# A change to a kernel

A Trainium2 kernel in raw Bass. Each change is traced through the code before it is run; then its result is given, and at the end why.

## The inputs

From the reference program:

~~~python
D_MODEL = 1024
BATCH = 1
SEQ = 256
DEPTH = 2
CHUNK = 64
N_A_LAYERS = max(1, DEPTH // 2)
N_B_LAYERS = DEPTH - N_A_LAYERS
N_HEADS = 16
HEAD_DIM = D_MODEL // N_HEADS
Q_BLOCK = 128
CONV_K = 31
N_EXPERTS = 16
N_GROUPS = 4
EXPERTS_PER_GROUP = N_EXPERTS // N_GROUPS
TOP_K = 2
D_EXPERT = D_MODEL
MOE_BLOCK = 256
ALPHA = (2.0 * DEPTH) ** 0.25
BETA = (8.0 * DEPTH) ** -0.25
LN_EPS = 1e-5
kernel_name = "yoco_conformer_fox_grouped_moe_deepnorm"
_drawn_inputs = setup_inputs
def setup_inputs(seed: int = 0) -> dict:
    key = jax.random.key(seed)
    ks = jax.random.split(key, 32)
    D, H, F, E = D_MODEL, N_HEADS, D_EXPERT, N_EXPERTS
    f32 = jnp.float32
    def nrm(i, shape, scale):
        return jax.random.normal(ks[i], shape, f32) * scale
    w_kvf = jnp.concatenate([
        nrm(20, (D, D), D ** -0.5),
        nrm(21, (D, D), BETA * D ** -0.5),
        nrm(22, (D, H), 0.1 * D ** -0.5)], axis=1)
    return {
        "x": nrm(0, (BATCH, SEQ, D), 1.0),
        "c": nrm(1, (BATCH, D), 1.0),
        "w_ada": nrm(2, (DEPTH, D, 6 * D), 0.1 * D ** -0.5),
        "b_ada": nrm(3, (DEPTH, 6 * D), 0.01),
        "ln_mix_g": 1.0 + nrm(4, (DEPTH, D), 0.02),
        "ln_mix_b": nrm(5, (DEPTH, D), 0.02),
        "ln_ffn_g": 1.0 + nrm(6, (DEPTH, D), 0.02),
        "ln_ffn_b": nrm(7, (DEPTH, D), 0.02),
        "w_pw1": nrm(8, (N_A_LAYERS, D, 2 * D), D ** -0.5),
        "b_pw1": nrm(9, (N_A_LAYERS, 2 * D), 0.01),
        "w_dw": nrm(10, (N_A_LAYERS, CONV_K, 1, D), CONV_K ** -0.5),
        "b_dw": nrm(11, (N_A_LAYERS, D), 0.01),
        "conv_ln_g": 1.0 + nrm(12, (N_A_LAYERS, D), 0.02),
        "conv_ln_b": nrm(13, (N_A_LAYERS, D), 0.02),
        "w_pw2": nrm(14, (N_A_LAYERS, D, D), BETA * D ** -0.5),
        "b_pw2": nrm(15, (N_A_LAYERS, D), 0.01),
        "w_ada_kv": nrm(16, (D, 2 * D), 0.1 * D ** -0.5),
        "b_ada_kv": nrm(17, (2 * D,), 0.01),
        "w_kvf": w_kvf,
        "b_f": 1.0 + 4.0 * jax.random.uniform(ks[23], (H,), f32),
        "w_q": nrm(24, (N_B_LAYERS, D, D), D ** -0.5),
        "w_o": nrm(25, (N_B_LAYERS, D, D), BETA * D ** -0.5),
        "router_w": nrm(26, (D, E), D ** -0.5),
        "router_b": nrm(27, (E,), 0.01),
        "w_gate": nrm(28, (DEPTH, E, D, F), D ** -0.5),
        "w_up": nrm(29, (DEPTH, E, D, F), D ** -0.5),
        "w_down": nrm(30, (DEPTH, E, F, D), BETA * F ** -0.5),
    }
def setup_inputs(seed=0):
    import zlib
    import numpy as np
    out = dict(_drawn_inputs(seed))
    spreads = {}
    factors = {'b_pw1': 3.617, 'conv_ln_g': 3.615, 'b_ada_kv': 4.046}
    for name, (base, spread) in spreads.items():
        noise = np.random.default_rng([zlib.crc32(name.encode()), seed]).standard_normal(out[name].shape)
        drawn = base * np.exp(spread * noise) if base else spread * noise
        out[name] = __import__('jax').numpy.asarray(drawn.astype(out[name].dtype))
    for name, factor in factors.items():
        out[name] = (out[name] * factor).astype(out[name].dtype)
    return out
~~~

## The kernel

This version passes the check below. Parts that the changes do not touch are left out, as marked.

~~~python
# ... lines 1 to 3 stand in the diff
from concourse import mybir
F32 = mybir.dt.float32
I32 = mybir.dt.int32
ALU = mybir.AluOpType
ACT = mybir.ActivationFunctionType
# ... lines 9 to 16 stand in the diff
def trunk_kernel(nc, x, c, w_ada, b_ada, ln_mix_g, ln_mix_b, ln_ffn_g, ln_ffn_b,
                 w_pw1, b_pw1, w_dw, b_dw, conv_ln_g, conv_ln_b, w_pw2, b_pw2,
                 w_ada_kv, b_ada_kv, w_kvf, b_f, w_q, w_o,
                 router_w, router_b, w_gate, w_up, w_down, out):
    DEPTH, E, D, F = w_gate.shape
    SEQ = x.shape[1]
# ... lines 23 to 26 left out
    TT = SEQ // P
    KD = D // P
    KH = KD // 2
    HALF = D // 2
# ... lines 31 to 38 stand in the diff
    SHIFTED = SEQ + 4 * (FOURS - 1)
    ADA_G = 4
# ... lines 41 to 47 left out
    L_MOE0 = L_ADA1_G0 + ADA_G
    L_ADA1_G1 = L_MOE0 + 6 * E
    L_WK = L_ADA1_G1 + ADA_G
    L_WV = L_WK + 2
    L_WQ = L_WV + 2
# ... lines 53 to 61 stand in the diff
        return w.rearrange("(h p k) f -> h p k f", h=2, p=P)
    wide_ada = [[w_ada[l, :, g * 2048:(g + 1) * 2048].rearrange("(p j k) f -> j p k f", j=ADA_G, k=2)
# ... lines 64 to 72 left out
    gate_h = w_gate.rearrange("l e (h p k) f -> (l e) h p k f", h=2, p=P)
    up_h = w_up.rearrange("l e (h p k) f -> (l e) h p k f", h=2, p=P)
    down_h = w_down.rearrange("l e (h p k) f -> (l e) h p k f", h=2, p=P)
    ctx = ExitStack()
    with ctx:
        def sb(name, shape, dt=F32):
# ... lines 79 to 89 stand in the diff
        colv = sb("colv", [P, KD, NROWS])
# ... lines 91 to 96 left out
        ident = sb("ident", [P, P])
        before = sb("before", [P, P])
        upto = sb("upto", [P, P])
# ... lines 100 to 106 stand in the diff
        eps = sb("eps", [P, 1])
# ... lines 108 to 118 left out
        r_w = sb("r_w", [P, TT, E])
# ... lines 120 to 126 stand in the diff
        def part(n, **kw):
# ... lines 128 to 141 stand in the diff
        colrows = part(D)
        brow = part(D)
        SG = part(2 * SEQ, to="p (b t) -> p b t", b=2)
        crstd = part(SEQ)
        taps4 = CV[:, KD - 1, :].rearrange("p (g k m) -> p g k m", g=4, k=KD)
        at[0] = 0
# ... lines 148 to 153 left out
        nfc = part(SEQ)
        hflat = hs[:, :, :].rearrange("p t d -> p (t d)")
        PR = hflat[:, 0:1152].rearrange("p (b n) -> p b n", b=3)
        PRT = hflat[:, 1152:1920].rearrange("p (b n) -> p b n", b=2)
        at[0] = 3 * KD * SEQ
# ... lines 159 to 166 stand in the diff
        c_in = sem("c_in")
# ... lines 168 to 189 left out
        spread_used = sem("spread_used")
        h_ready = sem("h_ready")
# ... lines 192 to 208 left out
        logits_done = sem("logits_done")
# ... lines 210 to 213 left out
        routed = sem("routed")
        G_built = sem("G_built")
        GW_built = sem("GW_built")
        X_summed = sem("X_summed")
# ... lines 218 to 224 stand in the diff
        hhT_copied = sem("hhT_copied")
        GW_turned = sem("GW_turned")
        GWT_copied = sem("GWT_copied")
        down_done = sem("down_done")
        yb_copied = sem("yb_copied")
# ... lines 230 to 271 left out
        SPREADS0 = 10
# ... lines 273 to 287 stand in the diff
            def load_pair(index, w):
# ... lines 289 to 301 stand in the diff
            load_wide(L_ADA0_G1, wide_ada[0][1])
# ... lines 303 to 315 left out
        def _(pool):
# ... lines 317 to 319 left out
            pool.memset(ident[:, :], 0.0).then_inc(consts, 1)
            pool.memset(before[:, :], 1.0).then_inc(consts, 1)
            pool.memset(upto[:, :], 1.0).then_inc(consts, 1)
            pool.memset(cmask[:, :], 0.0).then_inc(consts, 1)
            pool.memset(ones[:, :], 1.0).then_inc(consts, 1)
# ... lines 325 to 332 stand in the diff
            pool.wait_ge(consts, 10)
            pool.affine_select(out=ident[:, :], in_=ident[:, :], compare_op=ALU.not_equal, fill=1.0, base=0,
                               pattern=[[1, P]], channel_multiplier=-1).then_inc(consts, 1)
            pool.affine_select(out=before[:, :], in_=before[:, :], compare_op=ALU.is_gt, fill=0.0, base=0,
                               pattern=[[1, P]], channel_multiplier=-1).then_inc(consts, 1)
            pool.affine_select(out=upto[:, :], in_=upto[:, :], compare_op=ALU.is_ge, fill=0.0, base=0,
                               pattern=[[1, P]], channel_multiplier=-1).then_inc(consts, 1)
# ... lines 340 to 354 left out
            for h in range(2):
                pool.dma_start(wf[:, KH * h:KH * (h + 1), :],
                              w_kvf[HALF * h:HALF * (h + 1), 2 * D:2 * D + HEADS].rearrange("(p k) e -> p k e", p=P)).then_inc(router_in, 16)
# ... lines 358 to 360 left out
            for i, f in enumerate(CONV_PE):
                if i >= 2:
                    pool.wait_ge(shift_used, 4 * (i - 1))
                for q in range(4):
# ... lines 365 to 373 stand in the diff
                for q in range(4):
                    src = w.rearrange("(g q n) -> q g n", g=n, q=4)[q:q + 1]
                    act.dma_start(tile[32 * q:32 * q + 1, :, :], src).then_inc(signal, 16)
            for t in range(TT):
                act.dma_start(xs[:, t, :], x[0, t * P:(t + 1) * P, :]).then_inc(x_in, 16)
# ... lines 379 to 398 left out
            def layer_norm_root():
                act.wait_ge(y_ready, norms[0] // TT + 1)
                for t in range(TT):
                    act.activation(hs[:, t, :], PS[:, 2 * t:2 * t + 2, :].rearrange("p b n -> p (b n)"),
                                   ACT.Copy).then_inc(y_read, 1)
# ... lines 404 to 407 left out
            def moe(l):
# ... lines 409 to 442 stand in the diff
            for f in range(KD):
# ... lines 444 to 510 left out
            for t in range(TT):
                act.wait_ge(x_done, t + 1)
                act.dma_start(out[0, t * P:(t + 1) * P, :], xs[:, t, :]).then_inc(out_done, 16)
            act.wait_ge(out_done, 16 * TT)
# ... lines 515 to 527 stand in the diff
                    ins.then_inc(half_free, owed[0])
                    owed[0] = 0
            def ada_load(index, j, bank):
                arrived(index + j)
                for kk in range(2):
# ... lines 533 to 547 left out
            spreads = [0]
# ... lines 549 to 559 left out
            def spread_mod(tile, v):
                def row(i):
                    q = 2 * (v % 2) + i
                    return 32 * q, tile[32 * q:32 * q + 1, v // 2, :]
                spread_row(row)
# ... lines 565 to 573 stand in the diff
                for b in range(4):
# ... lines 575 to 581 stand in the diff
            def project(index, banks, done=None, chunk_ready=None):
                for h in range(2):
                    arrived(index + h)
                    for kk in range(KH):
# ... lines 586 to 600 left out
            def project_T(index, banks, done):
                for h in range(2):
                    arrived(index + h)
                    for kk in range(KH):
                        k = KH * h + kk
                        for f in range(KD):
                            last = pe.matmul(PS[:, banks + f // 2, (f % 2) * SEQ:(f % 2 + 1) * SEQ],
                                             quarter(index + h, kk, KH)[:, f * P:(f + 1) * P], hT[:, k, :],
                                             start=(k == 0 and f % 2 == 0), stop=(k == KD - 1),
                                             skip_group_check=True)
# ... lines 611 to 624 left out
            def moe(index, l):
# ... lines 626 to 649 left out
                if l == 0:
# ... lines 651 to 767 stand in the diff
                last.then_inc(y_ready, 1)
            n_pe = ctx.enter_context(pe.register("blocks_pe"))
            pe.reg_mov(n_pe, 0)
            pe.wait_ge(consts, CONSTS)
# ... lines 772 to 780 left out
            for q in range(4):
                for s in range(4):
                    of_shift = colv[:, :, s:TAPS:4]
                    last = pe.matmul(PS[32 * s:32 * s + 32, 1, 64 * q:64 * (q + 1)].rearrange("p (k m) -> p k m", k=KD)[:, :, 0:of_shift.shape[2]],
                                     ident[:, 32 * q:32 * q + 32], of_shift, start=True, stop=True,
                                     tile_position=(0, 32 * s), skip_group_check=True)
# ... lines 787 to 952 left out
        def _(dve):
            chain = [0]
            def link(ins):
                chain[0] += 1
                ins.then_inc(dchain, 1)
                dve.wait_ge(dchain, chain[0])
            turned, adas, spreads, norms, ys = [0], [0], [0], [0], [0]
# ... lines 960 to 970 left out
            def spread_banks():
                n = spreads[0]
                dve.wait_ge(spread, n + 1)
                spreads[0] += 1
                b = 4 + 2 * (n % 2)
                return PS[:, b:b + 2, :].rearrange("p b n -> p (b n)")
            def with_row(dst, src, op, done=None):
                row = spread_banks()
                for t in range(TT):
                    last = dve.tensor_tensor(dst[:, t, :], src[:, t, :], row, op)
                    if done is not None:
                        last.then_inc(done, 1)
                if done is not None:
                    return
# ... lines 985 to 994 stand in the diff
            hn = [0]
            def close_sublayer(ada_next=None, done=None):
                ys[0] += 1
                row = spread_banks()
# ... lines 999 to 1029 left out
            def moe(l):
# ... lines 1031 to 1056 left out
                link(dve.tensor_tensor(r_wn[:, :, 0:E], r_w[:, :, :], r_s[:, :].unsqueeze(2).to_broadcast([P, TT, E]), ALU.mult))
                dve.wait_ge(pos_done, l + 1)
                dve.wait_ge(sel_ready, l + 1)
                link(dve.scalar_tensor_tensor(out=r_pos[:, :, 0:E],
# ... lines 1061 to 1068 stand in the diff
                link(dve.tensor_scalar(blocks_i[:, :], r_n[:, :], 1.0, None, ALU.max))
# ... lines 1070 to 1123 stand in the diff
            dve.wait_ge(c_acted, 1)
            dve.tensor_copy(crep[:, :, :], cact[:, :].unsqueeze(2).to_broadcast([P, KD, 32])).then_inc(c_spread, 1)
# ... lines 1126 to 1139 left out
            for step, f, *taps in DVE_STEPS:
# ... lines 1141 to 1146 left out
                first, count = taps
                first = (first,) if isinstance(first, int) else first
                for i in range(count):
                    for fc, j0 in zip(f, first):
# ... lines 1151 to 1155 left out
                        else:
                            dve.wait_ge(dchain, tap_done[fc])
                            ins = dve.scalar_tensor_tensor(out=CV[:, fc, :], in0=U[:, fc, j:j + SEQ],
# ... lines 1159 to 1238 left out
def kernel(**inputs):
# ... lines 1240 to 1245 left out
    for name in _INS:
        a = _np.ascontiguousarray(inputs[name])
        arrays[f"in_{name}_dram"] = a
        args.append(nc.dram_tensor(f"in_{name}_dram", a.shape, _mybir.dt.from_np(a.dtype), kind="ExternalInput").ap())
    shape = arrays["in_x_dram"].shape
    args.append(nc.dram_tensor("out_0_dram", shape, _mybir.dt.float32, kind="ExternalOutput").ap())
# ... lines 1252 to 1254 left out
~~~

## The check

Each version is built for the chip and then run in the instruction-level simulator with its race detector on. The run must end, and the outputs must be finite and agree with the reference within bounds. A version can fail by a data race, a semaphore race, a deadlock, NaN or inf, wrong values, a read of memory that it has not written, or a refusal by the build. The simulator fills memory that was never written with NaN and refuses most reads of bytes that still belong to an earlier tile.

## Change 1, to the kernel above

~~~diff
--- before.py
+++ after.py
@@ -1,3 +1,4 @@
+import collections
 import math
 from contextlib import ExitStack
 import concourse.bass as bass
@@ -9,8 +10,8 @@
 AX = mybir.AxisListType
 P = 128
 BANK = 512
-SLOTS = 32
-STRIPS = 4
+SMALL = 32
+LARGE = 64
 RING = 8
 MASKED = -1e30
 LN_EPS = 1e-5
@@ -31,8 +32,7 @@
     PAD = TAPS - 1
     ALPHA = (2.0 * DEPTH) ** 0.25
     assert (D, F, TT, HD, E, DEPTH) == (1024, 1024, 2, 64, GROUPS * PER, 2)
-    QUART = D // STRIPS
-    assert HALF == BANK and SLOTS * STRIPS == P
+    assert HALF == BANK and LARGE == 2 * SMALL and 2 * LARGE == P
     ROW_BA, ROW_BB, ROW_BDW, ROW_LNG, ROW_LNB = range(TAPS, TAPS + 5)
     NROWS = TAPS + 5
     FOURS = (TAPS + 3) // 4
@@ -53,9 +53,25 @@
     L_ADA1_G2 = L_WQ + 2
     L_WO = L_ADA1_G2 + ADA_G
     L_MOE1 = L_WO + 2
-    UNROLL = 4
-    TURN = 6 * UNROLL
-    assert TURN % RING == 0 and E % UNROLL == 0
+    LOADS = L_MOE1 + 6 * E
+    EXTRA = 0
+    home, earlier, visit, opens = [], [], [], {}
+    waiting, last_in, visits = collections.deque(range(RING)), {}, collections.Counter()
+    for i in range(LOADS):
+        l = next((l for l, first in enumerate((L_MOE0, L_MOE1)) if first <= i < first + 6 * E), None)
+        if l is not None and i == (L_MOE0, L_MOE1)[l] + RING:
+            for s in range(RING, RING + EXTRA):
+                waiting.appendleft(s)
+                opens[i + s - RING] = l
+        if l is None:
+            waiting = collections.deque(s for s in waiting if s < RING)
+        s = waiting.popleft()
+        waiting.append(s)
+        home.append(s)
+        earlier.append(None if i in opens else last_in.get(s))
+        last_in[s] = i
+        visits[s] += 1
+        visit.append(visits[s])
     def halves(w):
         return w.rearrange("(h k p) f -> h p k f", h=2, p=P)
     def long_halves(w):
@@ -79,11 +95,13 @@
             return ctx.enter_context(nc.sbuf_tensor(name, shape, dt))
         def sem(name):
             return ctx.enter_context(nc.semaphore(name))
+        def slot(index):
+            return ring[:, home[index], :] if home[index] < RING else spare
         ring = sb("ring", [P, RING, KH * D])
         xs = sb("xs", [P, TT, D])
         hs = sb("hs", [P, TT, D])
-        hT = sb("hT", [P, KD, SEQ])
-        work = sb("work", [P, 7168])
+        work = sb("work", [P, 7168 + KD * SEQ])
+        hT = work[:, 7168:7168 + KD * SEQ].rearrange("p (k t) -> p k t", k=KD)
         modv = [sb(f"modv{l}", [P, 3, BANK]) for l in range(DEPTH)]
         modkv = sb("modkv", [P, 1, BANK])
         lnrows = sb("lnrows", [P, D])
@@ -100,7 +118,7 @@
         ones = sb("ones", [P, P])
         ones_d = sb("ones_d", [P, P])
         lane = sb("lane", [P, 32])
-        slot1 = sb("slot1", [P, SEQ + SLOTS])
+        slot1 = sb("slot1", [P, SMALL + SEQ + LARGE])
         cmask = sb("cmask", [P, P])
         plus1 = sb("plus1", [P, 3])
         later = sb("later", [P, 2 * GROUPS, PER])
@@ -120,7 +138,7 @@
         r_pos = sb("r_pos", [P, TT, E + 1])
         r_wn = sb("r_wn", [P, TT, E + 1])
         r_s = sb("r_s", [P, TT])
-        r_over = sb("r_over", [1, E, SEQ // SLOTS])
+        r_over = work[0:1, 4900:4900 + E * (SEQ // SMALL)].rearrange("o (e m) -> o e m", e=E)
         r_n = sb("r_n", [1, E])
         blocks_i = sb("blocks_i", [1, E], I32)
         at = [0]
@@ -128,14 +146,16 @@
             a = work[:, at[0]:at[0] + n]
             at[0] += n
             return a.rearrange(kw["to"], **{k: v for k, v in kw.items() if k != "to"}) if kw else a
-        Xg = part(QUART)
-        XT = part(QUART, to="p (c s) -> p c s", c=2)
+        Xg = part(BANK)
+        XT = part(KH * P, to="p (k c) -> p k c", k=KH)
         hh = part(BANK)
-        hhT = part(KH * 2 * SLOTS, to="p (c s) -> p c s", c=KH)
+        hhT = part(KH * P)
         yb = part(BANK)
-        G = part(TT * SLOTS, to="p (t s) -> p t s", t=TT)
-        GW = part(TT * P, to="p (t r s) -> p t r s", t=TT, r=STRIPS)
+        G = part(TT * LARGE, to="p (t s) -> p t s", t=TT)
+        GW = part(TT * P, to="p (t c) -> p t c", t=TT)
         GWT = part(SEQ)
+        assert at[0] <= 7168 + KD * SEQ - EXTRA * KH * D
+        spare = work[:, 7168 + KD * SEQ - KH * D:7168 + KD * SEQ]
         at[0] = 0
         U = part(KD * (SEQ + PAD + 1), to="p (k t) -> p k t", k=KD)
         CV = part(KD * SEQ, to="p (k t) -> p k t", k=KD)
@@ -159,8 +179,9 @@
         ltok, fq, rmax, nmax, rsum, rinv = (part(TT * HEADS, to="p (t h) -> p t h", t=TT) for _ in range(6))
         PS = ctx.enter_context(nc.psum_tensor("PS", [P, 8, BANK], F32))
         B_GATE, B_UP, B_Y, B_M = 4, 5, 6, 7
-        GU_BANK, X_BANK, GWT_BANK, HT_BANK, DOWN_BANK = 4, 5, 6, 7, 4
-        landed = [sem(f"landed{i}") for i in range(RING)]
+        GATE_BANK, UP_BANK, X_BANK, HT_BANK = 4, 5, 6, 7
+        GWT_BANK, DOWN_BANK = GATE_BANK, UP_BANK
+        landed = [sem(f"landed{i}") for i in range(RING + EXTRA)]
         half_free = sem("half_free")
         consts = sem("consts")
         colrows_in = sem("colrows_in")
@@ -218,7 +239,10 @@
         X_copied = sem("X_copied")
         X_turned = sem("X_turned")
         XT_copied = sem("XT_copied")
+        gate_done = sem("gate_done")
+        half_done = sem("half_done")
         gate_up_done = sem("gate_up_done")
+        half_down = sem("half_down")
         sil_ready = sem("sil_ready")
         hh_ready = sem("hh_ready")
         hh_turned = sem("hh_turned")
@@ -273,15 +297,13 @@
         block = ctx.enter_context(nc.Block())
         @block.sync
         def _(sp):
-            def load(index, source, turn=0):
-                if isinstance(turn, int):
-                    if index + 1 > RING:
-                        sp.wait_ge(half_free, index + 1 - RING)
-                else:
-                    sp.wait_ge(half_free, turn + (index + 1 - RING))
-                n = source.shape[-2]
-                sp.dma_start(ring[:, index % RING, :].rearrange("p (k f) -> p k f", k=n),
-                             source).then_inc(landed[index % RING], 16)
+            def load(index, source):
+                if index in opens:
+                    sp.wait_ge(logits_done, opens[index] + 1)
+                elif earlier[index] is not None:
+                    sp.wait_ge(half_free, earlier[index] + 1)
+                sp.dma_start(slot(index).rearrange("p (k f) -> p k f", k=source.shape[1]),
+                             source).then_inc(landed[home[index]], 16)
             def load_wide(index, w):
                 for j in range(ADA_G):
                     load(index + j, w[j])
@@ -289,13 +311,10 @@
                 for h in range(2):
                     load(index + h, w[h])
             def load_experts(index, l):
-                with sp.Fori(0, E // UNROLL) as turn:
-                    for i in range(UNROLL):
-                        e = turn * UNROLL + (l * E + i)
-                        for m, (w, h) in enumerate(((gate_h, 0), (up_h, 0), (gate_h, 1), (up_h, 1),
-                                                    (down_h, 0), (down_h, 1))):
-                            load(index + 6 * i + m,
-                                 w[bass.ds(e, 1), h].rearrange("o p k f -> (o p) k f"), turn * TURN)
+                for e in range(E):
+                    for m, (w, h) in enumerate(((gate_h, 0), (up_h, 0), (gate_h, 1), (up_h, 1),
+                                                (down_h, 0), (down_h, 1))):
+                        load(index + 6 * e + m, w[l * E + e, h])
             sp.dma_start(cact[:, :], c.rearrange("o (p k) -> (o p) k", p=P)).then_inc(c_in, 16)
             load_wide(L_ADA0_G0, wide_ada[0][0])
             load_wide(L_PW1, wide_pw1)
@@ -325,8 +344,8 @@
             pool.memset(ones_d[:, :], 1.0 / D).then_inc(consts, 1)
             pool.memset(plus1[:, :], 1.0).then_inc(consts, 1)
             pool.memset(eps[:, :], LN_EPS).then_inc(consts, 1)
-            slot1i = hflat[:, 0:SEQ + SLOTS].bitcast(I32)
-            pool.iota(slot1i, [[1, SEQ + SLOTS]], base=1 - SLOTS, channel_multiplier=0).then_inc(consts, 1)
+            slot1i = hflat[:, 0:SMALL + SEQ + LARGE].bitcast(I32)
+            pool.iota(slot1i, [[1, SMALL + SEQ + LARGE]], base=1 - SMALL, channel_multiplier=0).then_inc(consts, 1)
             for v in range(PER):
                 last = pool.memset(later[:, :, v:v + 1], float(PER - 1 - v))
             last.then_inc(consts, 1)
@@ -365,9 +384,21 @@
                     last = pool.tensor_tensor(stacks(i)[:, q], lane[:, :].unsqueeze(1).to_broadcast([P, FOURS, 32]),
                                               taps4[:, q, f, :].unsqueeze(2).to_broadcast([P, FOURS, 32]), ALU.mult)
                 last.then_inc(stack_ready, 1)
+            passes = ctx.enter_context(pool.register("passes_pool"))
+            pool.reg_mov(passes, 0)
+            def free_tiles(l):
+                pool.wait_ge(routed, l + 1)
+                with pool.Fori(0, E) as e:
+                    blocks = pool.value_load(blocks_i[0:1, bass.ds(e, 1)], min_val=1, max_val=SEQ // SMALL)
+                    pool.reg_add(passes, passes, (blocks + 1) // 2)
+                    for signal, tiles in ((half_done, 2), (gate_up_done, 2), (half_down, 1), (down_done, 1)):
+                        pool.wait_ge(signal, passes)
+                        pool.sem_inc(half_free, tiles)
+            free_tiles(0)
             pool.wait_ge(spread_used, SPREADS0)
             for r, w in enumerate((ln_mix_g, ln_mix_b, ln_ffn_g, ln_ffn_b)):
                 pool.dma_start(lnrows[32 * r:32 * r + 1, :], w[1:2, :]).then_inc(rows_in[1], 16)
+            free_tiles(1)
         @block.scalar
         def _(act):
             def load_bias(tile, w, n, signal):
@@ -409,34 +440,37 @@
                 act.wait_ge(lmax_ready, l + 1)
                 act.activation(r_ex[:, :, :], r_ex[:, :, :], ACT.Exp).then_inc(lexp_ready, 1)
                 def take_x(n):
-                    act.wait_ge(X_summed, n)
-                    act.activation(Xg, PS[:, X_BANK, 0:QUART], ACT.Copy).then_inc(X_copied, 1)
-                def gate(n):
-                    act.wait_ge(gate_up_done, n)
-                    act.activation(hh[64:P, :], PS[0:64, GU_BANK, :], ACT.Silu).then_inc(sil_ready, 1)
-                def take_result(n):
+                    act.wait_ge(X_summed, n + l)
+                    act.activation(Xg, PS[:, X_BANK, :], ACT.Copy).then_inc(X_copied, 1)
+                def large():
+                    n = act.snap(n_act) + 1
+                    act.wait_ge(gate_done, n)
+                    act.activation(hh, PS[:, GATE_BANK, :], ACT.Silu).then_inc(sil_ready, 1)
+                    take_x(n + 1)
                     act.wait_ge(hh_turned, n)
-                    act.activation(hhT.rearrange("p c s -> p (c s)"), PS[:, HT_BANK, 0:KH * 2 * SLOTS],
-                                   ACT.Copy).then_inc(hhT_copied, 1)
+                    act.activation(hhT, PS[:, HT_BANK, :], ACT.Copy).then_inc(hhT_copied, 1)
                     act.wait_ge(down_done, n)
                     act.activation(yb, PS[:, DOWN_BANK, :], ACT.Copy).then_inc(yb_copied, 1)
+                    act.reg_add(n_act, n_act, 1)
+                def small():
+                    n = act.snap(n_act) + 1
+                    act.wait_ge(gate_up_done, n)
+                    act.activation(hh[64:P, :], PS[0:64, GATE_BANK, :], ACT.Silu).then_inc(sil_ready, 1)
+                    take_x(n + 1)
+                    act.wait_ge(hh_turned, n)
+                    act.activation(hhT[:, 0:KH * LARGE], PS[:, HT_BANK, 0:KH * LARGE], ACT.Copy).then_inc(hhT_copied, 1)
+                    act.wait_ge(down_done, n)
+                    act.activation(yb, PS[:, DOWN_BANK, :], ACT.Copy).then_inc(yb_copied, 1)
+                    act.reg_add(n_act, n_act, 1)
                 act.wait_ge(routed, l + 1)
                 take_x(act.snap(n_act) + 1)
                 with act.Fori(0, E) as e:
-                    blocks = act.value_load(blocks_i[0:1, bass.ds(e, 1)], min_val=1, max_val=SEQ // SLOTS)
+                    blocks = act.value_load(blocks_i[0:1, bass.ds(e, 1)], min_val=1, max_val=SEQ // SMALL)
                     with act.If(blocks > 1):
-                        with act.Fori(0, blocks - 1):
-                            n = act.snap(n_act) + 1
-                            gate(n)
-                            take_x(n + 1)
-                            take_result(n)
-                            act.reg_add(n_act, n_act, 1)
-                    n = act.snap(n_act) + 1
-                    gate(n)
-                    with act.If(e < E - 1):
-                        take_x(n + 1)
-                    take_result(n)
-                    act.reg_add(n_act, n_act, 1)
+                        with act.Fori(0, blocks // 2):
+                            large()
+                    with act.If(blocks % 2 > 0):
+                        small()
             n_act = ctx.enter_context(act.register("blocks_act"))
             act.reg_mov(n_act, 0)
             copy_hT()
@@ -515,13 +549,9 @@
         @block.tensor
         def _(pe):
             def quarter(index, k, n):
-                return ring[:, index % RING, :].rearrange("p (k f) -> p k f", k=n)[:, k, :]
-            def arrived(index, turn=None):
-                rounds = index // RING
-                if turn is None:
-                    pe.wait_ge(landed[index % RING], 16 * (rounds + 1))
-                else:
-                    pe.wait_ge(landed[index % RING], turn * (16 * TURN // RING) + 16 * (rounds + 1))
+                return slot(index).rearrange("p (k f) -> p k f", k=n)[:, k, :]
+            def arrived(index):
+                pe.wait_ge(landed[home[index]], 16 * visit[index])
             owed = [0]
             def behind(ins):
                 if owed[0]:
@@ -565,9 +595,6 @@
             def spread_ln(r):
                 spread_row(lambda i: (32 * r, lnrows[32 * r:32 * r + 1, i * BANK:(i + 1) * BANK]))
             hs_turned = [0]
-            hs_by_chunk = hs[:, :, :].rearrange("s t (h p k) -> s t h k p", h=2, k=KH)
-            def hs_chunk(t, h, k):
-                return hs_by_chunk[:, t, h, k, :]
             def turn_h():
                 n = hs_turned[0]
                 pe.wait_ge(h_ready, 2 * n + 2)
@@ -575,7 +602,7 @@
                     for k in (2 * b, 2 * b + 1):
                         for t in range(TT):
                             last = pe.transpose(PS[:, b, (k % 2) * SEQ + t * P:(k % 2) * SEQ + (t + 1) * P],
-                                                hs_chunk(t, k // KH, k % KH), ident[:, :])
+                                                hs[:, t, k * P:(k + 1) * P], ident[:, :])
                     last.then_inc(h_turned, 1)
                 hs_turned[0] += 1
                 pe.wait_ge(hT_copied, 4 * (n + 1))
@@ -651,117 +678,124 @@
                     zero_sums()
                     pe.wait_ge(ada_added, 5)
                 def sum_x(n):
-                    pe.wait_ge(G_built, n)
+                    pe.wait_ge(G_built, n + l)
                     for t in range(TT):
-                        for q in range(STRIPS):
-                            chunks = hs_by_chunk[:, t, q // 2, 2 * (q % 2):2 * (q % 2) + 2, :]
-                            last = pe.matmul(PS[SLOTS * q:SLOTS * (q + 1), X_BANK, 0:QUART], G[:, t, :],
-                                             chunks, start=(t == 0),
-                                             stop=(t == TT - 1), tile_position=(0, SLOTS * q),
-                                             skip_group_check=True)
+                        for h in range(2):
+                            last = pe.matmul(PS[LARGE * h:LARGE * (h + 1), X_BANK, :], G[:, t, :],
+                                             hs[:, t, h * HALF:(h + 1) * HALF], start=(t == 0), stop=(t == TT - 1),
+                                             tile_position=(0, LARGE * h), skip_group_check=True)
                     last.then_inc(X_summed, 1)
                 def turn_x(n):
-                    pe.wait_ge(X_copied, n)
-                    for cc in range(2):
-                        last = pe.transpose(PS[:, X_BANK, QUART + cc * P:QUART + (cc + 1) * P],
-                                            Xg[:, cc * P:(cc + 1) * P], ident[:, :])
+                    pe.wait_ge(X_copied, n + l)
+                    for kk in range(KH):
+                        last = pe.transpose(PS[:, X_BANK, kk * P:(kk + 1) * P], Xg[:, kk * P:(kk + 1) * P], ident[:, :])
                     last.then_inc(X_turned, 1)
-                def gate_up(n, load, turn, frees):
-                    pe.wait_ge(XT_copied, n)
-                    for h in range(2):
-                        arrived(load + 2 * h, turn)
-                        arrived(load + 2 * h + 1, turn)
-                        for kk in range(KH):
-                            q, cc = 2 * h + kk // 2, kk % 2
-                            for strip in range(STRIPS):
-                                half = strip % 2
-                                last = pe.matmul(PS[SLOTS * strip:SLOTS * (strip + 1), GU_BANK, :],
-                                                 XT[:, cc, SLOTS * q:SLOTS * (q + 1)],
-                                                 quarter(load + 2 * h + strip // 2, kk, KH)[:, half * BANK:(half + 1) * BANK],
-                                                 start=(h == 0 and kk == 0), stop=(h == 1 and kk == KH - 1),
-                                                 tile_position=(0, SLOTS * strip), skip_group_check=True)
-                        if h == 0 and frees:
-                            last.then_inc(half_free, 2)
-                    last.then_inc(gate_up_done, 1)
-                def turn_gw_await_hh(n, frees):
+                def turn_gw(n):
                     pe.wait_ge(GW_built, n)
                     for t in range(TT):
-                        if t == TT - 1:
-                            pe.wait_ge(hh_ready, n)
-                        last = pe.transpose(PS[:, GWT_BANK, t * P:(t + 1) * P],
-                                            GW[:, t, :, :].rearrange("p r s -> p (r s)"), ident[:, :])
-                        if frees and t == 0:
-                            last.then_inc(half_free, 2)
+                        last = pe.transpose(PS[:, GWT_BANK, t * P:(t + 1) * P], GW[:, t, :], ident[:, :])
                     last.then_inc(GW_turned, 1)
-                def turn_hh(n):
+                def combine(n):
+                    pe.wait_ge(yb_copied, n + l + 1)
+                    pe.wait_ge(GWT_copied, n + l + 1)
+                    for t in range(TT):
+                        for h in range(2):
+                            pe.matmul(PS[:, 2 * t + h, :], GWT[LARGE * h:LARGE * (h + 1), t * P:(t + 1) * P],
+                                      yb[LARGE * h:LARGE * (h + 1), :], start=False, stop=False,
+                                      skip_group_check=True)
+                def columns(tile, k, half):
+                    return quarter(tile, k, KH)[:, half * BANK:(half + 1) * BANK]
+                def large(load):
+                    n = pe.snap(n_pe) + 1
+                    def product(tile, h, bank, signal):
+                        arrived(tile)
+                        for kk in range(KH):
+                            for half in range(2):
+                                last = pe.matmul(PS[LARGE * half:LARGE * (half + 1), bank, :],
+                                                 XT[:, kk, LARGE * h:LARGE * (h + 1)], columns(tile, kk, half),
+                                                 start=(h == 0 and kk == 0), stop=(h == 1 and kk == KH - 1),
+                                                 tile_position=(0, LARGE * half), skip_group_check=True)
+                        if signal is not None:
+                            last.then_inc(signal, 1)
+                    pe.wait_ge(XT_copied, n + l)
+                    product(load, 0, GATE_BANK, None)
+                    combine(n - 1)
+                    product(load + 1, 0, UP_BANK, half_done)
+                    product(load + 2, 1, GATE_BANK, gate_done)
+                    product(load + 3, 1, UP_BANK, gate_up_done)
+                    sum_x(n + 1)
+                    pe.wait_ge(hh_ready, n)
                     for cc in range(KH):
-                        last = pe.transpose(PS[:, HT_BANK, cc * 2 * SLOTS:(cc + 1) * 2 * SLOTS],
+                        last = pe.transpose(PS[:, HT_BANK, cc * P:(cc + 1) * P],
+                                            hh.rearrange("s (p k) -> s k p", k=KH)[:, cc, :], ident[:, :])
+                    last.then_inc(hh_turned, 1)
+                    turn_gw(n)
+                    turn_x(n + 1)
+                    pe.wait_ge(hhT_copied, n)
+                    for h in range(2):
+                        arrived(load + 4 + h)
+                        for kk in range(KH):
+                            for half in range(2):
+                                last = pe.matmul(PS[LARGE * half:LARGE * (half + 1), DOWN_BANK, :],
+                                                 hhT[:, kk * P + LARGE * h:kk * P + LARGE * (h + 1)],
+                                                 columns(load + 4 + h, kk, half),
+                                                 start=(h == 0 and kk == 0), stop=(h == 1 and kk == KH - 1),
+                                                 tile_position=(0, LARGE * half), skip_group_check=True)
+                        last.then_inc((half_down, down_done)[h], 1)
+                    pe.wait_ge(GWT_copied, n + l + 1)
+                    pe.reg_add(n_pe, n_pe, 1)
+                def small(load):
+                    n = pe.snap(n_pe) + 1
+                    pe.wait_ge(XT_copied, n + l)
+                    for h in range(2):
+                        arrived(load + 2 * h)
+                        arrived(load + 2 * h + 1)
+                        for kk in range(KH):
+                            for strip in range(4):
+                                last = pe.matmul(PS[SMALL * strip:SMALL * (strip + 1), GATE_BANK, :],
+                                                 XT[:, kk, LARGE * h:LARGE * h + SMALL],
+                                                 columns(load + 2 * h + strip // 2, kk, strip % 2),
+                                                 start=(h == 0 and kk == 0), stop=(h == 1 and kk == KH - 1),
+                                                 tile_position=(0, SMALL * strip), skip_group_check=True)
+                                if h == 1 and kk == strip == 0:
+                                    last.then_inc(gate_done, 1)
+                        last.then_inc((half_done, gate_up_done)[h], 1)
+                        if h == 0:
+                            combine(n - 1)
+                    sum_x(n + 1)
+                    pe.wait_ge(hh_ready, n)
+                    turn_gw(n)
+                    for cc in range(KH):
+                        last = pe.transpose(PS[:, HT_BANK, cc * LARGE:(cc + 1) * LARGE],
                                             hh[64:P, :].rearrange("s (p k) -> s k p", k=KH)[:, cc, :], ident[64:P, 64:P])
                     last.then_inc(hh_turned, 1)
-                def down(n, load, turn, frees):
+                    turn_x(n + 1)
                     pe.wait_ge(hhT_copied, n)
                     for h in range(2):
-                        arrived(load + 4 + h, turn)
+                        arrived(load + 4 + h)
                         for kk in range(KH):
                             for half in range(2):
                                 strip = 2 * half + kk % 2
-                                last = pe.matmul(PS[SLOTS * strip:SLOTS * (strip + 1), DOWN_BANK, :],
-                                                 hhT[:, kk, SLOTS * h:SLOTS * (h + 1)],
-                                                 quarter(load + 4 + h, kk, KH)[:, half * BANK:(half + 1) * BANK],
+                                last = pe.matmul(PS[SMALL * strip:SMALL * (strip + 1), DOWN_BANK, :],
+                                                 hhT[:, kk * LARGE + SMALL * h:kk * LARGE + SMALL * (h + 1)],
+                                                 columns(load + 4 + h, kk, half),
                                                  start=(h == 0 and kk < 2), stop=(h == 1 and kk >= KH - 2),
-                                                 tile_position=(0, SLOTS * strip), skip_group_check=True)
-                        if h == 0 and frees:
-                            last.then_inc(half_free, 1)
-                    last.then_inc(down_done, 1)
-                def combine(n, frees):
-                    pe.wait_ge(yb_copied, n)
-                    pe.wait_ge(GWT_copied, n)
-                    for t in range(TT):
-                        for q in range(2):
-                            last = pe.matmul(PS[:, 2 * t + q, :],
-                                             GWT[64 * q:64 * (q + 1), t * P:(t + 1) * P],
-                                             yb[64 * q:64 * (q + 1), :], start=False, stop=False,
-                                             skip_group_check=True)
-                            if frees and t == q == 0:
-                                last.then_inc(half_free, 1)
-                def expert(load, turn, blocks, closes_turn):
-                    with pe.If(blocks > 1):
-                        with pe.Fori(0, blocks - 1):
-                            n = pe.snap(n_pe) + 1
-                            gate_up(n, load, turn, False)
-                            sum_x(n + 1)
-                            turn_gw_await_hh(n, False)
-                            turn_hh(n)
-                            turn_x(n + 1)
-                            down(n, load, turn, False)
-                            combine(n, False)
-                            pe.reg_add(n_pe, n_pe, 1)
-                    n = pe.snap(n_pe) + 1
-                    gate_up(n, load, turn, True)
-                    if closes_turn:
-                        with pe.If(turn < E // UNROLL - 1):
-                            sum_x(n + 1)
-                    else:
-                        sum_x(n + 1)
-                    turn_gw_await_hh(n, True)
-                    turn_hh(n)
-                    if closes_turn:
-                        with pe.If(turn < E // UNROLL - 1):
-                            turn_x(n + 1)
-                    else:
-                        turn_x(n + 1)
-                    down(n, load, turn, True)
-                    combine(n, True)
+                                                 tile_position=(0, SMALL * strip), skip_group_check=True)
+                        last.then_inc((half_down, down_done)[h], 1)
+                    pe.wait_ge(GWT_copied, n + l + 1)
                     pe.reg_add(n_pe, n_pe, 1)
                 pe.wait_ge(routed, l + 1)
                 first = pe.snap(n_pe) + 1
                 sum_x(first)
                 turn_x(first)
-                with nc.Fori(0, E // UNROLL, engines=bass.OrderedEngineSet([pe.engine]), hint_back_edge=True) as turn:
-                    for i in range(UNROLL):
-                        blocks = pe.value_load(blocks_i[0:1, bass.ds(turn * UNROLL + i, 1)], min_val=1,
-                                               max_val=SEQ // SLOTS)
-                        expert(index + 6 * i, turn, blocks, i == UNROLL - 1)
+                for e in range(E):
+                    blocks = pe.value_load(blocks_i[0:1, e:e + 1], min_val=1, max_val=SEQ // SMALL)
+                    with pe.If(blocks > 1):
+                        with pe.Fori(0, blocks // 2):
+                            large(index + 6 * e)
+                    with pe.If(blocks % 2 > 0):
+                        small(index + 6 * e)
+                combine(pe.snap(n_pe))
                 for b in range(4):
                     last = pe.matmul(PS[:, b, 0:1], ident[0:1, 1:2].to_broadcast([1, P]), hs[0:1, 0, 0:1],
                                      start=False, stop=True, skip_group_check=True)
@@ -985,10 +1019,18 @@
                 last.then_inc(spread_used, 1)
                 dve.wait_ge(spread_used, spreads[0])
             def modulate():
-                with_row(hs, xs, ALU.mult)
+                def by_chunk(a):
+                    return a.rearrange("s (h p k) -> s h k p", h=2, k=KH)
+                def chunks(t):
+                    return hs[:, t, :].rearrange("s (h k p) -> s h k p", h=2, k=KH)
                 row = spread_banks()
                 for t in range(TT):
-                    dve.tensor_tensor(hs[:, t, :], hs[:, t, :], row, ALU.add).then_inc(h_ready, 1)
+                    last = dve.tensor_tensor(chunks(t), by_chunk(xs[:, t, :]), by_chunk(row), ALU.mult)
+                last.then_inc(spread_used, 1)
+                dve.wait_ge(spread_used, spreads[0])
+                row = spread_banks()
+                for t in range(TT):
+                    dve.tensor_tensor(chunks(t), chunks(t), by_chunk(row), ALU.add).then_inc(h_ready, 1)
                 hn[0] += 2
                 dve.wait_ge(h_ready, hn[0])
                 dve.sem_inc(spread_used, 1)
@@ -1061,8 +1103,8 @@
                                               in0=PS[:, B_UP, 0:TT * E].rearrange("p (t e) -> p t e", t=TT),
                                               scalar=1.0, in1=r_sel[:, :, :], op0=ALU.add, op1=ALU.mult))
                 cnt = PS[0:1, B_M, 0:E]
-                NB = SEQ // SLOTS
-                limits = slot1[0:1, SLOTS - 1:SLOTS - 1 + SEQ].rearrange("o (m s) -> o m s", s=SLOTS)[:, :, 0]
+                NB = SEQ // SMALL
+                limits = slot1[0:1, SMALL - 1:SMALL - 1 + SEQ].rearrange("o (m s) -> o m s", s=SMALL)[:, :, 0]
                 link(dve.tensor_tensor(r_over[:, :, :], cnt.unsqueeze(2).to_broadcast([1, E, NB]),
                                        limits.unsqueeze(1).to_broadcast([1, E, NB]), ALU.is_gt))
                 link(dve.tensor_reduce(r_n[:, :], r_over[:, :, :], AX.X, ALU.add))
@@ -1070,54 +1112,64 @@
                 dve.sem_inc(routed, 1)
                 if l == 0:
                     add_ada(modv[1], 0, B_Y)
-                def slots_of(end_slot):
-                    return slot1[:, bass.ds(end_slot, SLOTS)]
-                def build_G(e, end_slot):
+                def slots_of(start, n):
+                    return slot1[:, bass.ds(start + SMALL, n)]
+                def build_G(e, start):
                     for t in range(TT):
-                        last = dve.tensor_scalar(G[:, t, :], slots_of(end_slot), r_pos[:, t, bass.ds(e, 1)], None,
+                        last = dve.tensor_scalar(G[:, t, :], slots_of(start, LARGE), r_pos[:, t, bass.ds(e, 1)], None,
                                                  ALU.is_equal)
                     last.then_inc(G_built, 1)
-                def build_GW(e, end_slot):
-                    slots = slots_of(end_slot).unsqueeze(1).to_broadcast([P, STRIPS, SLOTS])
+                def build_GW(e, start, n):
+                    slots = slots_of(start, n).unsqueeze(1).to_broadcast([P, P // n, n])
                     for t in range(TT):
-                        last = dve.tensor_scalar(GW[:, t, :, :], slots, r_pos[:, t, bass.ds(e, 1)],
-                                                 r_wn[:, t, bass.ds(e, 1)], ALU.is_equal, ALU.mult)
+                        last = dve.tensor_scalar(GW[:, t, :].rearrange("p (r s) -> p r s", s=n), slots,
+                                                 r_pos[:, t, bass.ds(e, 1)], r_wn[:, t, bass.ds(e, 1)],
+                                                 ALU.is_equal, ALU.mult)
                     last.then_inc(GW_built, 1)
                 def take_xT(n):
-                    dve.wait_ge(X_turned, n)
-                    dve.tensor_copy(XT.rearrange("p c s -> p (c s)"), PS[:, X_BANK, QUART:2 * QUART]).then_inc(XT_copied, 1)
-                def times_up(n):
-                    dve.wait_ge(sil_ready, n)
-                    dve.tensor_tensor(hh[64:P, :], hh[64:P, :], PS[64:P, GU_BANK, :], ALU.mult).then_inc(hh_ready, 1)
+                    dve.wait_ge(X_turned, n + l)
+                    dve.tensor_copy(XT.rearrange("p k c -> p (k c)"), PS[:, X_BANK, :]).then_inc(XT_copied, 1)
                 def take_weights(n):
                     dve.wait_ge(GW_turned, n)
                     dve.tensor_copy(GWT, PS[:, GWT_BANK, 0:SEQ]).then_inc(GWT_copied, 1)
+                def large(e, start, next_e, next_start):
+                    n = dve.snap(n_dve) + 1
+                    build_GW(e, start, LARGE)
+                    build_G(next_e, next_start)
+                    dve.wait_ge(gate_up_done, n)
+                    dve.wait_ge(sil_ready, n)
+                    dve.tensor_tensor(hh, hh, PS[:, UP_BANK, :], ALU.mult).then_inc(hh_ready, 1)
+                    take_weights(n)
+                    take_xT(n + 1)
+                    dve.reg_add(n_dve, n_dve, 1)
+                def small(e, start):
+                    n = dve.snap(n_dve) + 1
+                    build_GW(e, start, SMALL)
+                    build_G(e + 1, 0)
+                    dve.wait_ge(sil_ready, n)
+                    dve.tensor_tensor(hh[64:P, :], hh[64:P, :], PS[64:P, GATE_BANK, :], ALU.mult).then_inc(hh_ready, 1)
+                    take_weights(n)
+                    take_xT(n + 1)
+                    dve.reg_add(n_dve, n_dve, 1)
+                dve.memset(yb, 0.0).then_inc(yb_copied, 1)
+                dve.memset(GWT, 0.0).then_inc(GWT_copied, 1)
                 dve.wait_ge(routed, l + 1)
-                build_G(0, SLOTS)
-                build_GW(0, SLOTS)
+                build_G(0, 0)
                 take_xT(dve.snap(n_dve) + 1)
                 with dve.Fori(0, E) as e:
-                    blocks = dve.value_load(blocks_i[0:1, bass.ds(e, 1)], min_val=1, max_val=SEQ // SLOTS)
+                    blocks = dve.value_load(blocks_i[0:1, bass.ds(e, 1)], min_val=1, max_val=SEQ // SMALL)
                     with dve.If(blocks > 1):
-                        with dve.Fori(0, blocks - 1) as j:
-                            n = dve.snap(n_dve) + 1
-                            build_G(e, (j + 2) * SLOTS)
-                            times_up(n)
-                            take_weights(n)
-                            take_xT(n + 1)
-                            build_GW(e, (j + 2) * SLOTS)
-                            dve.reg_add(n_dve, n_dve, 1)
-                    n = dve.snap(n_dve) + 1
-                    with dve.If(e < E - 1):
-                        build_G(e + 1, SLOTS)
-                    times_up(n)
-                    take_weights(n)
-                    with dve.If(e < E - 1):
-                        take_xT(n + 1)
-                        build_GW(e + 1, SLOTS)
-                    dve.reg_add(n_dve, n_dve, 1)
+                        with dve.Fori(0, blocks // 2) as j:
+                            dve.reg_add(more, blocks - 2 * j, -2)
+                            dve.reg_mov(more, blocks - 2 * j - 2)
+                            dve.reg_alu(more, more, 1, ALU.min)
+                            more_in = dve.snap(more, min_val=0, max_val=1)
+                            large(e, j * LARGE, e + 1 - more_in, (j + 1) * LARGE * more_in)
+                    with dve.If(blocks % 2 > 0):
+                        small(e, (blocks // 2) * LARGE)
             n_dve = ctx.enter_context(dve.register("blocks_dve"))
             dve.reg_mov(n_dve, 0)
+            more = ctx.enter_context(dve.register("more_dve"))
             dve.memset(U[:, :, 0:PAD], 0.0)
             link(dve.memset(U[:, :, PAD + SEQ:PAD + SEQ + 1], 0.0))
             dve.wait_ge(consts, CONSTS)
~~~

### Trace

1. Hunks in order.
 - Constants: SLOTS/STRIPS become SMALL=32, LARGE=64. Lists `home`, `earlier` and `visit` are built with EXTRA=0.
 - `hT` moves into `work`, `slot1` grows to 352, and `r_over` becomes a view of `work`.
 - MoE parts are resized. Banks become GATE 4, UP 5, X 6, HT 7, with GWT on 4 and DOWN on 5.
 - New semaphores are `gate_done`, `half_done` and `half_down`.
 - SP unrolls its expert loads, and Pool gains `free_tiles`, which increments `half_free`.
 - ACT, PE and DVE get large (64-slot) and small (32-slot) passes.
 - `hs` is stored chunked by `modulate`.
 - `combine(n-1)` moves into the next pass. The `e < E - 1` guards on the prefetch of the next X are gone.

2. Ring tables. With EXTRA=0 the deque rotates over 0..7, so `home[i]` = i%8, `earlier[i]` = i-8 and `visit` = i//8+1. `opens` is empty. `load` waits half_free >= i-7, as before. `spare` starts at 7168+2048-4096 = 5120, is a legal slice and is never used.

3. Space. The parts sum to 512*5 + 128 + 256 + 256 = 3200, below 9216. `r_over` occupies 4900..5027, clear of them and of `hT` at 7168. The earlier contents there belong to the conv or attention stage, on which the router depends. `hT` keeps its size, so growth is negligible.

4. Chunked `hs`. `chunks(t)` stores xs[h,p,k] at (h,k,p). `turn_h` then takes `hs[:, t, k*P:(k+1)*P]`, which is chunk k, the same values as the old `hs_chunk`. The operands have three free dims. The first op's `spread_used` inc and wait order the second op. The layout closes.

5. Slots. The iota starts at -31, so slot1[start+32] = start+1. `limits` begins at slot1[31] = 0 and steps 32. The largest start for G is 256, and 256+32+64 = 352 fits exactly. With blocks=3: large at 0, `more` = min(1,1) = 1, next G at 64, then small at (3//2)*64 = 64. With blocks=4, j=0 gives 1 and j=1 gives 0. The first `reg_add` into `more` is dead and harmless.

6. Pass arithmetic. In large, XT[p, kk, 64h+slot] meets gate tile h, the two column halves fill partitions 0-63 and 64-127, and GW repeats 64 slots twice. In small, strips 0-1 are gate and 2-3 up. `hh[64:P]` turns into 64 columns per kk, the parity strips of the down product are summed by K=64 in `combine`, and GW repeats 32 slots four times. Values agree.

7. Zero pass. `combine(0)` waits yb_copied >= 1, given by `dve.memset(yb, 0.0)`, and GWT likewise. In layer 1, n-1 = N0 waits N0+2: N0 copies plus two memsets. The final `combine` in layer 0 waits N0+1. The counts close.

8. Bank reuse inside the loop. Gate of pass n writes bank 4 after GWT_copied of n-1. UP writes bank 5 after `combine(n - 1)` waited for yb. X bank 6 is rewritten by `sum_x(n + 1)` after XT_copied(n). HT 7 is guarded by hhT_copied. Bank 4 takes GWT after hh_ready, by which time Silu has read it. A middle trip is safe.

9. Progress. ACT does Silu, then `take_x(n + 1)`. PE issues `sum_x(n + 1)` before waiting hh_ready, and DVE builds G before waiting for sil_ready. No cycle appears.

10. Last pass: what remains of the extra X? For e=15 DVE runs `build_G(e + 1, 0)` on column 16 of `r_pos`. The printed write covers `r_pos[:, :, 0:E]` only. Whether column E is filled stands in left-out lines. NaN under is_equal would give 0, and that X is discarded, so values survive, though an unwritten read is possible.

11. Same pass, bank 6. PE runs `turn_x(n + 1)`, then down, then `pe.wait_ge(GWT_copied, n + l + 1)`, then the final `combine` waiting yb_copied and GWT_copied, then the dummy matmuls and y_ready. DVE does `take_weights(n)` first and `take_xT(n + 1)` second. So GWT_copied is raised before DVE reads bank 6, and yb_copied comes from ACT. PE has no wait on XT_copied(N+1), because that wait opens a pass that does not exist here. The removed guard formerly made this last transfer absent.

12. Who writes bank 6 next? `spread_banks` uses b = 4+2*(n%2). SPREADS0=10 fits five per sublayer: two modulate, one gate, two norm rows. The gate row after MoE 0 is then index 7, banks 6 and 7. A double- or single-buffer wait on `spread_used` for it would ask for 6 or 7, reached before routing. So PE's spread write would not be ordered after DVE's XT read. The PSUM page says a bank touched by TensorE and VectorE needs a semaphore between them. The body of `spread_row` and the main order are left out, so an additional wait cannot be excluded.

13. `half_free`. PE still increments it through `behind`; Pool increments it for expert tiles. On entry, Pool's first inc follows half_done, which follows PE's earlier incs. On exit, let L = L_ADA1_G1. Tile L loads at half_free >= L-7, so PE may use it and increment while Pool has not yet made its last increments after down_done. SP's wait at L-3 could then be met by either engine's increment. The printed lines show no PE wait on Pool there, except possibly `rows_in[1]` in left-out lines. PE's own order keeps the data right, but the count has two unordered sources.

14. Weighing. Layout, indices, counts and the steady loop close. The open faults all lie at the end of `moe`. The first is the unguarded last X transfer on bank 6, against the spread that follows. The second is the mixed increments of `half_free`. The third is the unwritten `r_pos` column, which rests on unseen lines. The spread comes directly after y_ready, so a data race is the likeliest first failure, with a pass possible if an unseen wait orders it.

Verdict before the run: it fails with a data race (chance of passing: 42 in 100).

### Result

The version read memory that it had not written, or went out of bounds.

~~~text
RuntimeError: Attempt to read data for sbuf tensor r_pos (id: 44) accessed memory that's uninitialized
~~~

## Trying a fix

Step 10 found it: for e=15 the DVE reads column 16 of `r_pos` through `build_G(e + 1, 0)` or `large`'s `next_e`, while the printed write covers `0:E`. The repair must fill that column with a value no slot matches. `build_GW` stays within `e`, so `r_wn` needs nothing.

~~~diff
--- before.py
+++ after.py
@@ -1152,4 +1152,5 @@
                     take_xT(n + 1)
                     dve.reg_add(n_dve, n_dve, 1)
+                link(dve.memset(r_pos[:, :, E:E + 1], 0.0))
                 dve.memset(yb, 0.0).then_inc(yb_copied, 1)
                 dve.memset(GWT, 0.0).then_inc(GWT_copied, 1)
~~~

Column 16 becomes 0 and slots 1 to 64 never equal it, so the surplus G and X are zero. `link` orders the write before the reads. Steps 12 and 13 may now show: the last `take_xT` on bank 6 has no printed wait before the next spread, and Pool's last `half_free` increments are unordered with PE's. Left-out lines may order both. Chance of passing: 52 in 100.

The patched version failed with a data race.

~~~text
PsumBankConflict: PSUM bank conflict (core 0): PE WRITE(PS) and the earlier DVE READ(PS) both use PSUM bank 6, partitions 0-31, and nothing orders them: the earlier instruction is DVE instruction #385 and engine PE is only synchronized with DVE instructions through #384. Two engines may not access one 2048-byte PSUM bank within the same 32-partition quadrant at the same time, reads included and whether or not their bytes overlap (here partitions 0-127 on DVE and 0-127 on PE): the bank is one single-ported RAM per partition and the hardware does not arbitrate. On trn2 the NEFF runs to completion and NRT reports TRAINIUM_NC_ERROR_TYPE_PSUM_COLLISION (NRT_EXEC_COMPLETED_WITH_ERR, code 1004), a colliding read can return corrupted data and a colliding Activation or DVE write is mostly dropped; measured for every pairing of a PE write, an Activation read or write and a DVE read or write in one block, clean across quadrants and across banks. Order the two with a semaphore wait, or put them on different banks. (neuron-cc's scheduler fences such pairs, in a pass concourse does not run; Tile s
~~~

### A second try, on top of the first

The `r_pos` message is gone, and the fault it hid shows. PE writes bank 6 over partitions 0-127 after a DVE read there; PE is synchronized only through DVE #384, and the read is #385. The message is cut at its end. The read is likely step 12's surplus `take_xT(n + 1)`: `take_weights(n)` precedes it, so the last waits, GWT_copied and yb_copied, do not cover it. With N passes ended, XT_copied finally stands at N + l + 1, a count that only a next pass awaits. Removing the `e < E - 1` guards set this off. PE must await it before leaving `moe`, ahead of every later spread. Step 13's Pool increments lack the same closing wait: PE can raise `half_free` beside them. One new semaphore, raised when `free_tiles` ends, closes that too.

~~~diff
--- before.py
+++ after.py
@@ -244,4 +244,5 @@
         gate_up_done = sem("gate_up_done")
         half_down = sem("half_down")
+        tiles_freed = sem("tiles_freed")
         sil_ready = sem("sil_ready")
         hh_ready = sem("hh_ready")
@@ -395,4 +396,5 @@
                         pool.wait_ge(signal, passes)
                         pool.sem_inc(half_free, tiles)
+                pool.sem_inc(tiles_freed, 1)
             free_tiles(0)
             pool.wait_ge(spread_used, SPREADS0)
@@ -797,4 +799,6 @@
                         small(index + 6 * e)
                 combine(pe.snap(n_pe))
+                pe.wait_ge(XT_copied, pe.snap(n_pe) + l + 1)
+                pe.wait_ge(tiles_freed, l + 1)
                 for b in range(4):
                     last = pe.matmul(PS[:, b, 0:1], ident[0:1, 1:2].to_broadcast([1, P]), hs[0:1, 0, 0:1],
~~~

XT_copied reaches N0 + 1 after layer 0 and N0 + N1 + 2 after layer 1, exactly the awaited values, and its producer needs only X_turned, already given. Pool ends once the last down_done stands, so neither wait should deadlock. PE's later `half_free` increments now follow Pool's. Remaining risk: other unordered accesses in left-out lines, or a further fault still hidden. Chance of passing: 77 in 100.

The patched version passed the check.

The run confirms that `r_pos` and bank 6 no longer fail; the patched version was not run on a chip. The XT_copied wait cures the second fault. PE's closing matmuls on banks 0 to 3 now also wait for the last copy out of bank 6. The tries' "must" is too strict: any finite value would do in column 16, since that X is discarded, and leaving out the last prefetch on every engine, as before the change, would avoid both faults. No run tested `tiles_freed` alone, so its need is unproven, and in layer 1 no ring load follows that could need it.

## Why change 1 failed

The first rule broken is the check's own: a version can fail by a read of memory that it has not written, here DVE's read of column 16 of `r_pos`. Formerly `with dve.If(e < E - 1)` around `build_G` kept column 16 of `r_pos` unread. On a chip this read alone would do no harm by the code: `is_equal` gives a comparison result whatever the bytes, and the X built from it is never used, since the next layer starts with its own `build_G(0, 0)`. This was not run on a chip.

The second rule comes from the Trainium skill's page "PSUM — Partial Sum Buffer": TensorE and VectorE may not access one bank and quadrant at the same time, so a semaphore must order them. Before the change, the same kind of guard, on DVE's `take_xT` and on PE's last `turn_x`, left no copy out of the X bank outstanding after the last pass.

For `half_free` the rule is that an increment by which a wait for at least a count could be met in place of one that it counted must be ordered after that wait or after the increments it counted. Before the change PE made all of them.

The trace in hindsight. Step 10 reached the exact read but left it as "Whether column E is filled stands in left-out lines", and step 14 ranked it third. The printed code pointed further: the old guards kept every expert index below E, the only printed write stops at `0:E`, and the diff adds no fill for its new reader. The read comes before `y_ready`, so it stops the run ahead of the bank 6 fault. Step 10 also weighed the harmless value where the check objects to the read itself.

Steps 11 and 12 were right about bank 6: with the column filled, the run failed there. The printed message does not say which instruction made the PE write, so that it was a spread, and step 12's index 7, stay inferences. Step 13's two sources for one count follow from the printed lines. The last try ordered them without a run that showed them failing, and a wait in left-out lines may already order them.

Step 5 called 256 the largest start for G, but that is only the bound of the expression. With at most 8 blocks, `more_in` is 1 only up to j = 2, so the largest start reached is 192 and its slice ends at 288, inside the 352 columns.

To carry over. When a change drops a last-iteration guard from a prefetch, evaluate the prefetch index at the last trip and find the write of exactly that column. A tensor allocated one wider than its write range is in bounds there but may still be unwritten. Then find the wait that covers the last prefetch's final read: inside the loop the next pass supplied it, and after the loop something else has to.
